# A change to a kernel

A Trainium2 kernel in raw Bass. Each change is traced through the code before it is run; then its result is given, and at the end why.

## The inputs

From the reference program:

~~~python
D_MODEL = 1024
BATCH = 1
SEQ = 1024
DEPTH = 1
MIX_DIM = D_MODEL
RWKV_HEADS = 8
RWKV_HEAD_DIM = 64
RWKV_DIM = RWKV_HEADS * RWKV_HEAD_DIM
LORA_W = 64
LORA_A = 64
LORA_G = 128
DIFF_HEADS = 4
DIFF_HEAD_DIM = 64
DIFF_DIM = DIFF_HEADS * 2 * DIFF_HEAD_DIM
RWKV_COLS = 3 * RWKV_DIM + LORA_W + LORA_A + LORA_G
DIFF_COLS = 3 * DIFF_DIM
IN_COLS = RWKV_COLS + DIFF_COLS
Q_BLOCK = 128
D_FF = 2816
CONV_WIDTH = 3
DECAY_SCALE = math.exp(-0.5)
RWKV_LN_EPS = 64e-5
NORM_EPS = 1e-6
SUBLN_EPS = 1e-5
NEG_INF = -1e30
CHUNK = 64
HEAD_DIM = 64
H_FOX = 8
H_CHK = 8
W_FOX = H_FOX * HEAD_DIM
W_CHK = H_CHK * HEAD_DIM
LEFT_CHUNKS = 8
MAX_REL = 128
N_REL = 2 * MAX_REL + 1
N_BRANCH = 2
D_FF_2 = 4 * D_MODEL
EPS = 1e-6
NEG = -1e30
N_IN = 3 * W_FOX + H_FOX + 3 * W_CHK + N_BRANCH * D_MODEL
SPLITS = tuple(np.cumsum([W_FOX, W_FOX, W_FOX, H_FOX, W_CHK, W_CHK, W_CHK]).tolist())
_drawn_inputs = setup_inputs
def setup_inputs(seed=0):
    out = dict(first_inputs(seed))
    for name, value in second_inputs(seed + 1).items():
        if name != "x":
            out[name + "_2"] = value
    return out
def setup_inputs(seed=0):
    import zlib
    import numpy as np
    out = dict(_drawn_inputs(seed))
    spreads = {}
    factors = {'k_k': 8.0,
     'ln_x_b': 5.452,
     'lambda_q1': 8.0,
     'conv_b': 3.24,
     'norm1_2': 8.0,
     'rel_bias_2': 3.632,
     'norm2_2': 4.076,
     'final_norm_2': 2.673}
    for name, (base, spread) in spreads.items():
        noise = np.random.default_rng([zlib.crc32(name.encode()), seed]).standard_normal(out[name].shape)
        drawn = base * np.exp(spread * noise) if base else spread * noise
        out[name] = __import__('jax').numpy.asarray(drawn.astype(out[name].dtype))
    for name, factor in factors.items():
        out[name] = (out[name] * factor).astype(out[name].dtype)
    return out
~~~

## The kernel

This version passes the check below. Parts that the changes do not touch are left out, as marked.

~~~python
import math
from contextlib import ExitStack
from dataclasses import dataclass
import numpy as np
import concourse.bass as bass
from concourse import mybir
F32 = mybir.dt.float32
F32R = mybir.dt.float32r
ALU = mybir.AluOpType
ACT = mybir.ActivationFunctionType
AX_X = mybir.AxisListType.X
P = 128
T = 1024
D = 1024
KT = D // P
# ... lines 16 to 22 left out
FF_TILES = D_FF // P
# ... lines 24 to 72 left out
TILE_ORDER = [0, 4, 1, 5, 2, 6, 3, 7]
LAST_ORDER = [0, 3, 4, 5, 6, 1, 2, 7]
DOWN_PRODUCTS = ["P2", "P1", "P5", "P6", "P3", "P7", "P4"]
DOWN_BANK = {"P2": 4, "P5": 4, "P3": 4, "P1": 0, "P6": 0, "P7": 0, "P4": 0}
DOWN_OPENS = ("P2", "P1", "P5")
DOWN_TO = {"P2": (0, 0), "P1": (0, 0), "P6": (0, 1), "P5": (1, 1), "P7": (1, 1), "P3": (0, 1), "P4": (1, 0)}
# ... lines 79 to 83 left out
class DownHome:
    f_raw: object
    f_lo: object
    f_hi: object
    d_hi: object
    d_raw: object
    d_lo: object
@dataclass
class Down:
# ... lines 93 to 102 left out
    homes: list
    later: list
    kept1: list
# ... lines 106 to 111 stand in the diff
    pairs: int
    before: int
# ... lines 114 to 117 left out
class Steps:
    def __init__(self, sem, names):
        self.sem, self.names, self.at = sem, names, 0
        self.index = {name: k for k, name in enumerate(names)}
        assert len(self.index) == len(names)
    def start(self, eng):
        eng.sem_inc(self.sem, len(self.names))
    def done(self, instruction, name):
        assert self.names[self.at % len(self.names)] == name, (name, self.names[self.at % len(self.names)])
        self.at += 1
        instruction.then_inc(self.sem, 1)
    def wait(self, eng, name, j):
        eng.wait_ge(self.sem, j * len(self.names) + (len(self.names) + self.index[name] + 1))
    def wait_last(self, eng, names, j):
        if names:
            self.wait(eng, max(names, key=self.index.get), j)
    def wait_iterations(self, eng, j):
        eng.wait_ge(self.sem, j * len(self.names) + len(self.names))
def build_program(nc, a, out):
    ctx = ExitStack()
    with ctx:
        base = 16512
        KB = 1024
        def at(name, offset_kb, shape, dt=F32):
            return nc.alloc_sbuf_tensor_at(name, shape, dt, offset=base + int(offset_kb * KB))
        def sem(name):
            return ctx.enter_context(nc.semaphore(name))
# ... lines 145 to 150 stand in the diff
        wraw = at("wraw", 80, [P, 2, KT, P])
        cols = at("cols", 204, [P, NCOLS])
        ident = at("ident", 205.25, [P, P])
        spread_even = at("spread_even", 205.75, [P, P])
        spread_odd = at("spread_odd", 207, [P, P])
        ones = at("ones", 207.5, [P, 32])
        headones = at("headones", 206.25, [P, P])
        small = at("small", 206.75, [P, 64])
        rstd = at("rstd", 144, [P, T])
        src = at("src", 184, [P, 2, T])
# ... lines 161 to 167 stand in the diff
        xin = at("xin", 112, [P, TT, D])
        shifted = at("shifted", 148, [P, T + 8])
# ... lines 170 to 243 left out
        ps = ctx.enter_context(nc.psum_tensor("ps", [P, 8, HALF], F32))
# ... lines 245 to 353 left out
        x_sq = sem("x_sq")
# ... lines 355 to 357 left out
        ss_done = sem("ss_done")
        stat_root = sem("stat_root")
        spread_set = sem("spread_set")
        spread_done = sem("spread_done")
        rstd_copied = sem("rstd_copied")
        rstd_ready = sem("rstd_ready")
# ... lines 364 to 373 left out
        def col(name, i, n=1):
            return cols[:, COL[name] + i:COL[name] + i + n]
        def col_at(name, i):
            return cols[:, bass.ds(COL[name] + i, 1)]
        def w_cols(w, col0, rows=D):
            return w[0:rows, bass.ds(col0, P)].rearrange("(k p) c -> p k c", p=P)
        def load_w(sp, n, s, source, first=False):
# ... lines 381 to 420 left out
        def square_act(act, q, tile, part=slice(0, T)):
            if q >= 2:
                act.wait_ge(ss_done, q - 1)
            nc.scalar.activation(sq[:, q % 2, part], tile, ACT.Square).then_inc(x_sq, 1)
        def square_halves(act, q, half, waits):
            act.wait_ge(ss_done, q - 1)
            for h, (done, count) in enumerate(waits):
                act.wait_ge(done, count)
                ins = nc.scalar.activation(sq[:, q % 2, h * HALF:(h + 1) * HALF], half(h), ACT.Square)
# ... lines 430 to 448 stand in the diff
            quarter_sums(ss, True, False)
            if summed < KT - 1:
                pe.wait_ge(x_sq, q + KT - 1)
                quarter_sums(sq[:, 0, :], False, False).then_inc(ss_done, 1)
            pe.wait_ge(x_sq, q + KT)
# ... lines 454 to 463 stand in the diff
            for w, half in ((spread_even, 0), (spread_odd, 1)):
                for r in range(2):
                    mm = nc.tensor.matmul(ps[:, 6 + r, half * T // 4:(half + 1) * T // 4], w[ROWS[r], :], root[ROWS[r], :],
# ... lines 467 to 475 stand in the diff
            act.wait_ge(spread_done, k + 1)
            nc.scalar.activation(rstd[:, :], spread, ACT.Copy).then_inc(rstd_copied, 1)
        def square_sum_dve(dve, q, part=ALL):
            dve.wait_ge(x_sq, q + 1)
            if q % KT == 0:
                if q:
                    dve.wait_ge(stat_root, q // KT)
                nc.vector.tensor_copy(ss[:, part], sq[:, q % 2, part]).then_inc(ss_done, 1)
            else:
                dve.wait_ge(ss_done, q)
                nc.vector.tensor_tensor(ss[:, part], ss[:, part], sq[:, q % 2, part], ALU.add).then_inc(ss_done, 1)
        def prep_act(act, r, q, gain, ready, part=ALL):
            kt, tile = r % KT, src_first[r % 4] if r < KT else src[:, r % 2, part]
            act.wait_ge(ready[0], ready[1])
            nc.scalar.activation(xh[:, kt, part], tile, ACT.Identity, scale=col(gain, kt)).then_inc(x_hi, 1)
            square_act(act, q, tile, part)
        def prep_dve(dve, r, q, gain, sums=False, part=ALL):
            kt, tile = r % KT, src_first[r % 4] if r < KT else src[:, r % 2, part]
            dve.wait_ge(x_hi, r + 1)
            nc.vector.scalar_tensor_tensor(out=xl[:, kt, part], in0=tile, scalar=col(gain, kt),
                                           in1=xh[:, kt, part].bitcast(F32), op0=ALU.mult, op1=ALU.subtract)\
                .then_inc(x_lo, 1)
            if sums:
# ... lines 499 to 511 stand in the diff
                return three_products(2 * t, wh[:, t, kt, :], wl[:, t, kt, :], xh[:, kt, :], xl[:, kt, :],
                                      kt == 0, kt == KT - 1)
            for kt in range(KT):
                square_sum_pe(pe, q0 + kt)
# ... lines 516 to 518 left out
                pe.wait_ge(x_lo, r0 + kt + 1)
# ... lines 520 to 541 left out
        ROWS = [slice(0, CHUNK), slice(CHUNK, P)]
# ... lines 543 to 545 left out
        pre_root = Steps(sem("pre_root"), ["ksq", "r0", "r1"])
# ... lines 547 to 569 left out
        out_act = Steps(sem("out_act"), ["square", "root", "ln0", "ln1", "hi"])
        out_dve = Steps(sem("out_dve"), ["sum", "mean", "center", "var", "rr", "norm", "gate0", "gate1"])
# ... lines 572 to 582 left out
        def prepare_pe(pe, j, what):
            mm = nc.tensor.matmul
            if what == "lora0" or what == "lora1":
                h = int(what[-1])
                half = slice(h * HALF, (h + 1) * HALF)
# ... lines 588 to 653 left out
        def level_pe(pe, j, l, what):
# ... lines 655 to 671 left out
            for b in range(NBLK):
                for hh in range(2):
                    for r in range(2):
                        of = 1 - r if crossed(l - 1, hh) else r
# ... lines 676 to 867 left out
        def prepare_act(act, j, what):
            if what[:4] == "lora":
                h = int(what[-1])
                half = slice(h * HALF, (h + 1) * HALF)
# ... lines 872 to 925 left out
        def ln_act(act, j):
            for h in range(2):
                out_pe.wait(act, f"tY{h}", j)
                out_act.done(fn_act(y_mix[:, h * HALF:(h + 1) * HALF], ps[:, out_bank(j) + 4 * h, :], ACT.Identity,
                                    bias=col("ln_x_b", j), scale=col("ln_x_w", j)), f"ln{h}")
# ... lines 931 to 1080 left out
            out_dve.done(nc.vector.tensor_reduce(y_mean[:, :, :], yb[:, :, :, :], AX_X, ALU.add), "sum")
# ... lines 1082 to 1418 left out
        def d1_program_act(act):
# ... lines 1420 to 1433 left out
            def scale(b, n):
# ... lines 1435 to 1442 left out
            def root(b):
# ... lines 1444 to 1505 left out
        def d1_program_dve(dve):
# ... lines 1507 to 1564 left out
            def shift(count=None):
                for u in shifts[:count]:
# ... lines 1567 to 1572 left out
                    else:
                        of = unshifted[u - 12]
# ... lines 1575 to 1684 left out
        PAIRS, FOX_PAIRS = 8, 4
# ... lines 1686 to 1725 left out
        TURN_BANK = turn_banks()
# ... lines 1727 to 1976 left out
        def turned_copy(eng, steps, b, n, m, g):
# ... lines 1978 to 1984 left out
            of = ps[:, TURN_BANK[b, n, m, g], 0:count * P].rearrange("p (k q) -> p k q", k=count)
# ... lines 1986 to 2132 left out
        def a2_loads(sp, b):
# ... lines 2134 to 2139 left out
            for to, of, m, to_half, of_half in ((qs2, qk_hi, 0, 0, 0), (qs2, qk_lo, 0, 1, 0), (qs2, qk_lo, 1, 0, 1),
# ... lines 2141 to 2143 left out
                sp.dma_start(to[ROWS[to_half], m, :].bitcast(F32), of[tile][ROWS[of_half], :]).then_inc(a2_loaded, 16)
# ... lines 2145 to 2148 left out
        def a2_bias_loads(sp, b):
            j = b % FOX_PAIRS
            for m in range(2):
                row = (cneg_d[2 * j + m:2 * j + m + 1, :] if b < FOX_PAIRS else rel_d[2 * j + m:2 * j + m + 1])
# ... lines 2153 to 2163 left out
        def a2_program_sp(sp):
# ... lines 2165 to 2178 left out
            for t in range(PAIRS - 1):
                for h in range(2):
                    sp.wait_ge(parked_stored[h], 32 * (t + 1))
                sp.dma_start(xh[:, t, :].bitcast(F32), parked[t, 0]).then_inc(park_loaded[t], 16)
                sp.dma_start(xl[:, t, :].bitcast(F32), parked[t, 1]).then_inc(park_loaded[t], 16)
# ... lines 2184 to 2186 left out
        down_done = sem("down_done")
# ... lines 2188 to 2217 left out
        g_loaded = [sem(f"g_loaded{s}") for s in range(4)]
        act2_stored = [sem(f"act2_stored{s}") for s in range(2)]
# ... lines 2220 to 2227 stand in the diff
        w7_act = Steps(sem("w7_act"), ["h01", "hA", "hB", "h6"])
        w7_dve = Steps(sem("w7_dve"), ["S1", "S2", "S3", "S4", "l01", "lA", "lB", "l6"])
# ... lines 2230 to 2242 left out
        def post_scale(dve, kt, part=ALL):
            by = spread if part == ALL else ps[:, 6, :]
            nc.vector.tensor_tensor(y[:, kt, part], y[:, kt, part], by, ALU.mult).then_inc(scaled, 1)
        def post_add(dve, k, kt, gain, r0, q0, part=ALL):
# ... lines 2247 to 2249 left out
            dve.wait_ge(x_lo, r0 + kt - 1)
            dve.wait_ge(x_sq, q0 + kt - 1)
            dve.wait_ge(src_stored[s], 16 * ((r0 + 8 * k + kt) // 2))
            nc.vector.scalar_tensor_tensor(out=src[:, s, part], in0=y[:, kt, part], scalar=col(gain, kt),
                                           in1=hres[:, s, part], op0=ALU.mult, op1=ALU.add).then_inc(added, 1)
        def post_norm(dve, k, post_gain, r0, q0, pre_gain, part=ALL):
            dve.wait_ge(spread_done, 2 * k + 2)
            post_scale(dve, 0, part)
            for kt in range(KT):
                post_add(dve, k, kt, post_gain, r0, q0, part)
# ... lines 2260 to 2263 left out
                else:
                    dve.wait_ge(added, KT * (k + 1))
# ... lines 2266 to 2273 stand in the diff
                if kt < KT - 1:
                    prep_act(act, r0 + kt, q0 + kt, pre_gain, (added, KT * k + kt + 1), part)
                else:
                    act.wait_ge(added, KT * (k + 1))
                    square_act(act, q0 + kt, src[:, kt % 2, part], part)
                ins = nc.scalar.activation(y[:, kt, part], src[:, kt % 2, part], ACT.Identity, scale=col(pre_gain, kt))
                if kt == KT - 1:
                    t7_act.done(ins, "raw")
                act.dma_start(residual[kt][:, part], src[:, kt % 2, part]).then_inc(src_stored[kt % 2], 16)
        def post_norm_loads(sp, k, part=ALL):
# ... lines 2284 to 2286 left out
            for kt in range(KT):
                if kt >= 2:
                    sp.wait_ge(added, KT * k + kt - 1)
                elif k:
                    h1_dve.wait(sp, f"r{KT - 2 + kt}", 0)
                sp.dma_start(hres[:, kt % 2, part], residual[kt][:, part]).then_inc(h_loaded[kt % 2], 16)
        def second_half_squares_act(act, m):
# ... lines 2294 to 2297 left out
            if m >= 2:
                h1_dve.wait(act, f"a{m - 2}", 0)
            h1_act.done(nc.scalar.activation(sq[:, m % 2, SECOND], y[:, m, SECOND], ACT.Square), f"q{m}")
        def second_half_sum_dve(dve, m):
            h1_act.wait(dve, f"q{m}", 0)
            if m == 0:
                dve.wait_ge(stat_root, 3)
                ins = nc.vector.tensor_copy(ss[:, SECOND], sq[:, 0, SECOND])
            else:
                h1_dve.wait(dve, f"a{m - 1}", 0)
                ins = nc.vector.tensor_tensor(ss[:, SECOND], ss[:, SECOND], sq[:, m % 2, SECOND], ALU.add)
            h1_dve.done(ins, f"a{m}")
# ... lines 2310 to 2324 stand in the diff
        def second_half_loads(sp, kt):
            if kt >= 2:
                h1_dve.wait(sp, f"r{kt - 2}", 0)
# ... lines 2328 to 2348 stand in the diff
            h1_act.done(nc.scalar.activation(xh[:, kt, SECOND], tile, ACT.Identity, scale=col("norm1_2", kt)), f"x{kt}")
# ... lines 2350 to 2364 stand in the diff
                    pe.wait_ge(down_added, down_added_by(down1, "P4", bank))
                half_tile(bank, u, kt, SECOND)
                if kt in after:
# ... lines 2368 to 2374 stand in the diff
                                      start=kt == 0 and k == 0, stop=kt == KT - 1 and k == 2)
# ... lines 2376 to 2382 stand in the diff
                pe.wait_ge(x_lo, 16 + kt + 1)
                mm = half_tile(0, 0, kt, FIRST)
                if 1 <= kt < KT - 1:
# ... lines 2386 to 2397 stand in the diff
        def down_weight_loads(d, i):
            return {"P5": 1 if d.tokens else 2, "P6": 1 if d.tokens else 0}.get(d.steps[i][0], 1)
        def down_loaded_by(d, i):
            s = i % 4
            whole = sum(16 * (1 + down_weight_loads(e, j)) for e in downs[:downs.index(d)] for j in range(s, len(e.steps), 4))
            return whole + sum(16 * (1 + down_weight_loads(d, j)) for j in range(s, i + 1, 4))
        def down_done_by(d, i, b=3):
            return 4 * (d.first + i) + b + 1
# ... lines 2406 to 2409 left out
        def down_weight(d, k, h, c):
            r = (k * sum(d.kts) + sum(d.kts[:c])) * P
            return d.weights[r:r + d.kts[c] * P, h * HALF:(h + 1) * HALF].rearrange("(k p) n -> p k n", p=P)
        def down_load(sp, d, i):
            name, c = d.steps[i]
            n, home, loaded = d.kts[c], down_home(d, i), g_loaded[i % 4]
            if name == "P4" and d.last:
                if c < 3:
                    sp.wait_ge(loaded, down_loaded_by(d, i - 4))
# ... lines 2419 to 2425 stand in the diff
                sp.wait_ge(loaded, down_loaded_by(d, i - 4))
                if name == "P1":
                    sp.wait_ge(down_done, down_done_by(d, i - 5))
            k = sum(d.kts[:c])
# ... lines 2430 to 2443 left out
        def down_sums_dve(dve, d, i):
# ... lines 2445 to 2451 left out
            if name == "P5":
                if d.tokens:
                    dve.wait_ge(down_done, down_done_by(d, d.steps.index(("P1", c))))
# ... lines 2455 to 2457 left out
            elif name == "P6":
# ... lines 2459 to 2461 left out
                else:
                    dve.wait_ge(down_done, down_done_by(d, d.steps.index(("P1", c))))
# ... lines 2464 to 2498 left out
                                          skip_group_check=True)
            return mm
# ... lines 2501 to 2512 stand in the diff
        def down_last_products(pe, d):
            last = len(d.steps) - 1
            for i in (last - 1, last):
                down_ready_pe(pe, d, i)
            for b in range(4):
                down_block(d, last - 1, b, False, False).then_inc(down_done, 1)
                down_block(d, last, b, False, True).then_inc(down_done, 1)
        def down_sum_done(eng, d, name, b):
            last = len(d.steps) - 1
            if name == "P4":
                eng.wait_ge(down_done, 4 * (d.first + last - 1) + 2 * (b + 1))
            else:
                eng.wait_ge(down_done, down_done_by(d, d.steps.index((name, len(d.kts) - 1)), b))
        def down_ends(d):
            return {i: name for i, (name, c) in enumerate(d.steps) if c == len(d.kts) - 1 and name != "P4"}
        def feature_add(dve, d, name, b):
            row, h = DOWN_TO[name]
            down_sum_done(dve, d, name, b)
            part, bank = y[:, 4 * row + b, h * HALF:(h + 1) * HALF], ps[:, DOWN_BANK[name] + b, :]
            if name in ("P2", "P6", "P5", "P4"):
                if name == "P4":
                    dve.wait_ge(x_sq, 24 + 4 + b + 1)
                ins = nc.vector.tensor_copy(part, bank)
            else:
                dve.wait_ge(down_added, down_added_by(d, {"P1": "P2", "P7": "P5", "P3": "P6"}[name], b))
                ins = nc.vector.tensor_tensor(part, bank, part, ALU.add)
            ins.then_inc(down_added, 1)
        def token_add(dve, d, name, b):
            row, h = DOWN_TO[name]
            down_sum_done(dve, d, name, b)
            part = yo[:, 4 * row + b, h * HALF:(h + 1) * HALF]
            bank, scale = ps[:, DOWN_BANK[name] + b, :], token_s2[:, 4 * row + b:4 * row + b + 1]
# ... lines 2545 to 2556 left out
        def first_half_squares_act(act, m):
            q, b = 24 + m, m % 4
            act.wait_ge(ss_done, q - 1)
            if m < 4:
                act.wait_ge(down_added, down_added_by(down1, "P1", b))
                tile = y[:, m, FIRST]
            else:
                down_sum_done(act, down1, "P4", b)
                tile = ps[:, DOWN_BANK["P4"] + b, :]
            nc.scalar.activation(sq[:, q % 2, FIRST], tile, ACT.Square).then_inc(x_sq, 1)
# ... lines 2567 to 2609 left out
        def last_token_add(dve):
            dve.wait_ge(gain_loaded, 16)
            for m in range(TT + 1):
                if 4 <= m < TT:
                    token_add(dve, down2, "P4", m - 4)
                if m:
                    t = m - 1
                    dve.wait_ge(out_stat, 2 * m)
                    nc.vector.reciprocal(token_rstd[:, t:t + 1], token_ss[:, t:t + 1]).then_inc(out_row, 1)
# ... lines 2619 to 2622 left out
        def token_roots_act(act):
            for m in range(TT):
                if m < 4:
                    act.wait_ge(rt_added, rt_added_by(KT - 1))
                else:
                    act.wait_ge(down_added, down_added_by(down2, "P4", m - 4))
# ... lines 2629 to 2631 left out
                nc.scalar.activation(token_ss[:, m:m + 1], token_ss[:, m:m + 1], ACT.Sqrt, bias=small[:, 0:1],
                                     scale=1.0 / D).then_inc(out_stat, 1)
        def homes(name, places):
            return [DownHome(at(f"{name}_fr{k}", h[0], TWO_HALF), at(f"{name}_fl{k}", h[0], TWO_HALF, F32R),
                             at(f"{name}_fh{k}", h[1], TWO_HALF, F32R), at(f"{name}_dh{k}", h[2], TWO_HALF, F32R),
                             at(f"{name}_dr{k}", h[3], TWO_HALF), at(f"{name}_dl{k}", h[3], TWO_HALF, F32R))
                    for k, h in enumerate(places)]
        kts1, kts2 = [2, 2, 2, 2, 2, 1], [2] * 8
        down1 = Down(down_steps(kts1), kts1, 0, 0, False, a["w_down"], act1_d,
                     {"P2": 0, "P3": 1, "P1": 2, "P5": 3, "P6": 4, "P7": 5, "P4": 6},
                     {"P2": (1, 0), "P1": (0, 0), "P5": (0, 1), "P7": (1, 1), "P3": (1, 0), "P4": (1, 1)}, ("P5", "P6", "P7", "P3"),
                     homes("h1", [(68, 164, 84, 76), (168, 100, 88, 96), (172, 92, 104, 176), (64, 80, 108, 72)]),
# ... lines 2644 to 2650 stand in the diff
                     homes("h2", [(76, 80, 84, 88), (68, 176, 120, 180), (92, 96, 104, 108), (72, 112, 116, 100)]), [],
                     [at(f"q1_{c}", 128 + 4 * c, TWO_HALF) for c in range(8)],
                     [at(f"q2_{c}", 160 + 4 * c if c < 4 else 168 + 4 * c, TWO_HALF) for c in range(8)], [])
        downs = [down1, down2]
        LAST1, TURNS = (d.steps.index(("P4", 0)) for d in downs)
        def x7_scale(act, k, ready):
            i, odd = k // 2, k % 2
            act.wait_ge(ready[0], ready[1])
            x7_act.done(nc.scalar.activation(x7_raw[i][:, odd:odd + 5:4, :],
                                             src[:, odd, :].rearrange("p (h n) -> p h n", h=2), ACT.Identity,
                                             scale=col("norm2_2", TILE_ORDER[k])), f"a{odd}")
# ... lines 2662 to 2676 left out
        def w7_load(sp, p):
# ... lines 2678 to 2680 left out
            else:
                p7_pe.wait(sp, "P4", PAIR0 + p - 2)
# ... lines 2683 to 2768 left out
        def pair_sums(dve, p, what):
            row, half, bank, part, name, copy, last = {
# ... lines 2771 to 2777 left out
        def pair_squares(dve, p, row):
            if p == 0:
                dve.wait_ge(src_stored[row], 16 * 20)
# ... lines 2781 to 2804 left out
        def token_sums(pe):
            pe.wait_ge(evac_done, U_UP2)
            pe.wait_ge(ss_done, 47)
            pe.wait_ge(x_sq, 48)
# ... lines 2809 to 2813 left out
        def token_scales(dve):
# ... lines 2815 to 2818 left out
            nc.vector.reciprocal(token_s2[:, :], token_s2[:, :]).then_inc(token_scaled, 1)
            dve.wait_ge(token_scaled, 2)
        T7_SUMS = {"T1": (0, 0, 1, 0, 0), "T3": (2, 4, 1, 0, 1), "T2": (1, 4, 1, None, 0), "T4": (3, 4, 0, None, 1)}
        def t7_sum(dve, j, name):
            to, left, half, right, of = T7_SUMS[name]
# ... lines 2824 to 2966 left out
        def r7_scale(dve, g, p, x):
# ... lines 2968 to 2972 left out
            row = "gv".index(x)
# ... lines 2974 to 2984 left out
        def ff1_tap(act, t, x):
# ... lines 2986 to 2991 left out
            ff1_act.done(nc.scalar.activation(cb[:, r, :], ub[:, r, 2:T + 2], ACT.Identity,
                                              scale=col("conv_w", 2 * 2 * FF_TILES + F1_TILE[t] + FF_TILES * r),
                                              bias=col("conv_b", F1_TILE[t] + FF_TILES * r)), f"c{x}")
# ... lines 2995 to 3245 left out
        def _(pool):
# ... lines 3247 to 3270 left out
            for h in range(2):
                rows = ROWS[h]
# ... lines 3273 to 3348 left out
        def _(act):
# ... lines 3350 to 3446 left out
            for i in range(3, LAST1 + 3):
# ... lines 3448 to 3450 left out
                elif i == LAST1:
                    root_table_act(act)
                    for m in range(4):
                        second_half_squares_act(act, m)
                        first_half_squares_act(act, m)
                elif i == LAST1 + 1:
                    for m in range(4, KT):
# ... lines 3458 to 3478 stand in the diff
            rstd_copy_act(act, 4)
            split_hi(act, U_QKV2 + 2, U_QKV2 % 2)
# ... lines 3481 to 3483 left out
            nc.scalar.activation(fa_abs[:, :], fa_abs[:, :], ACT.Exp, scale=-1.0).then_inc(fa_act, 1)
            act.wait_ge(fa_act, 2)
            nc.scalar.activation(fa_abs[:, :], fa_abs[:, :], ACT.Ln, bias=ones[0:FOX_HEADS, 0:1]).then_inc(fa_act, 1)
# ... lines 3487 to 3536 left out
            for k in range(KT):
# ... lines 3538 to 3546 left out
                act.dma_start(residual[TILE_ORDER[k]], src[:, odd, :]).then_inc(src_stored[odd], 16)
# ... lines 3548 to 3585 left out
        def _(pe):
# ... lines 3587 to 3591 left out
            nc.tensor.matmul(ps[:, 4, 0:1], spread_even[0:1, :], lam_dots[:, 2:3], start=True, stop=True).then_inc(lam_pe, 1)
# ... lines 3593 to 3637 left out
            e1_act.wait(pe, "c21", F1_PAIRS - 2)
            e1_dve.wait(pe, "c12", F1_PAIRS - 2)
            for i in range(len(down1.steps) - 2):
# ... lines 3641 to 3649 stand in the diff
                unit_products(pe, U_QKV2 + u, (U_QKV2 + u) % 2)
            for p in range(Q2_PAIRS):
                r7_products(pe, ring2, p)
# ... lines 3653 to 3666 left out
            for m in range(KT):
# ... lines 3668 to 3671 left out
                for kt in range(KT):
                    if m == 0 and kt < PAIRS - 1:
                        pe.wait_ge(park_loaded[kt], 64 if kt < HEADS1 else 32)
                    elif m == 0:
                        a2_dve.wait(pe, f"xl{PAIRS - 1}1", 0)
# ... lines 3677 to 3706 left out
        def _(dve):
# ... lines 3708 to 3711 left out
            for k, w in enumerate((spread_even, spread_odd)):
                nc.vector.memset(w[:, :], 0.0).then_inc(spread_set, 1)
                dve.wait_ge(spread_set, 3 * k + 1)
                for r in range(2):
                    row = 64 * r + 32 * k
                    nc.vector.memset(w[row:row + 1, :], 1.0).then_inc(spread_set, 1)
# ... lines 3718 to 3728 left out
            nc.vector.tensor_copy(small[:, 2:3], ps[:, 4, 0:1]).then_inc(lam_dve, 1)
            dve.wait_ge(cols_ready, 16)
            for kt in range(KT + 1):
                s = kt % 2
                if kt < KT:
                    dve.wait_ge(xt_done, kt + 1)
                    if kt >= 4:
                        dve.wait_ge(x_lo, kt - 3)
                        dve.wait_ge(x_sq, kt - 3)
# ... lines 3738 to 3819 left out
            for i in range(3, LAST1 + 2):
# ... lines 3821 to 3828 left out
                if i == LAST1:
                    for m in range(4):
                        second_half_sum_dve(dve, m)
                        square_sum_dve(dve, 24 + m, FIRST)
            second_half_sum_dve(dve, KT - 1)
# ... lines 3834 to 3855 stand in the diff
            dve.wait_ge(rstd_copied, 3)
            dve.wait_ge(mm_done, U_FA + 1)
# ... lines 3858 to 3863 left out
            nc.vector.tensor_scalar(fa[:, :], fa[:, :], small[0:FOX_HEADS, 5:6], None, ALU.add).then_inc(fa_dve, 1)
# ... lines 3865 to 3925 left out
            for k in range(KT):
# ... lines 3927 to 3930 left out
                if k >= 2:
                    dve.wait_ge(x_sq, 40 + k - 1)
                    x7_act.wait(dve, f"a{odd}", i - 1)
                nc.vector.tensor_tensor(src[:, odd, :], bank2(n % 2), hres2[:, odd, :], ALU.add).then_inc(evac_done, 1)
# ... lines 3935 to 4013 left out
~~~

## The check

Each version is built for the chip and then run in the instruction-level simulator with its race detector on. The run must end, and the outputs must be finite and agree with the reference within bounds. A version can fail by a data race, a semaphore race, a deadlock, NaN or inf, wrong values, a read of memory that it has not written, or a refusal by the build. The simulator fills memory that was never written with NaN and refuses most reads of bytes that still belong to an earlier tile.

## Change 1, to the kernel above

~~~diff
--- before.py
+++ after.py
@@ -106,6 +106,7 @@
     kept2: list
     last: list
 CHUNK = 64
+EIGHTH = T // 8
 @dataclass
 class Ring:
     first: int
@@ -145,6 +146,7 @@
         def dram(name, shape):
             return nc.dram_tensor(name, shape, F32, kind="Internal").ap()
         xh = at("xh", 0, [P, KT, T], F32R)
+        xraw = at("xraw", 0, [P, KT, T])
         xl = at("xl", 32, [P, KT, T], F32R)
         wh = at("wh", 64, [P, 2, KT, P], F32R)
         wl = at("wl", 72, [P, 2, KT, P], F32R)
@@ -161,7 +163,7 @@
         src_first = [src[:, 0, :], src[:, 1, :], at("src2", 157, [P, T])[:, :], at("src3", 161, [P, T])[:, :]]
         sq = at("sq", 192, [P, 2, T])
         ss = at("ss", 200, [P, T])
-        root1 = at("root1", 144, [P, T // 4])
+        root1 = at("root1", 144, [P, EIGHTH])
         sq1 = at("sq1", 32, [P, KT, T])
         root = at("root", 200, [P, T // 4])
         y = at("y", 112, [P, KT, T])
@@ -430,19 +432,30 @@
             ins.then_inc(x_sq, 1)
         STAT_BANK = 4
         HALF_BANK = 5
+        FIRST_COLS, SECOND_COLS = slice(0, EIGHTH), slice(EIGHTH, 2 * EIGHTH)
         QUARTERS = [slice(32 * q, 32 * q + 32) for q in range(4)]
         QUARTER_TOKENS = [slice(q * T // 4, (q + 1) * T // 4) for q in range(4)]
         ALL, FIRST, SECOND = slice(0, T), slice(0, HALF), slice(HALF, T)
-        def quarter_sums(of, start, stop, quarters=(0, 1, 2, 3), bank=STAT_BANK):
-            for q in quarters:
-                mm = nc.tensor.matmul(ps[QUARTERS[q], bank, 0:T // 4], ones[:, :], of[:, QUARTER_TOKENS[q]],
+        def half_sums(of, start, stop, bank, to):
+            for j in range(4):
+                mm = nc.tensor.matmul(ps[QUARTERS[j], bank, to], ones[:, :], of[:, j * EIGHTH:(j + 1) * EIGHTH],
                                       start=start, stop=stop)
             return mm
-        def square_sum_pe(pe, q, quarters=(0, 1, 2, 3)):
+        def quarter_sums(of, start, stop):
+            for q in range(4):
+                mm = nc.tensor.matmul(ps[QUARTERS[q], STAT_BANK, 0:T // 4], ones[:, :], of[:, QUARTER_TOKENS[q]],
+                                      start=start, stop=stop)
+            return mm
+        def square_sum_pe(pe, q):
             if q and q % KT == 0:
                 pe.wait_ge(stat_root, q // KT)
             pe.wait_ge(x_sq, q + 1)
-            quarter_sums(sq[:, q % 2, :], q % KT == 0, q % KT == KT - 1, quarters).then_inc(ss_done, 1)
+            quarter_sums(sq[:, q % 2, :], q % KT == 0, q % KT == KT - 1).then_inc(ss_done, 1)
+        def first_half_square_sum_pe(pe, q):
+            if q % KT == 0:
+                pe.wait_ge(stat_root, q // KT)
+            pe.wait_ge(x_sq, q + 1)
+            half_sums(sq[:, q % 2, FIRST], q % KT == 0, q % KT == KT - 1, STAT_BANK, FIRST_COLS).then_inc(ss_done, 1)
         def post_sums_pe(pe, q, summed=KT - 1):
             pe.wait_ge(stat_root, q // KT)
             pe.wait_ge(ss_done, q + summed)
@@ -454,10 +467,10 @@
             quarter_sums(sq[:, 1, :], False, True).then_inc(ss_done, 1)
         def first_half_sums_pe(pe, q):
             pe.wait_ge(ss_done, q + KT - 2)
-            quarter_sums(ss, True, False, (0, 1), HALF_BANK)
+            half_sums(ss[:, FIRST], True, False, HALF_BANK, FIRST_COLS)
             for m in (KT - 2, KT - 1):
                 pe.wait_ge(x_sq, q + m + 1)
-                quarter_sums(sq[:, m % 2, :], False, m == KT - 1, (0, 1), HALF_BANK).then_inc(ss_done, 1)
+                half_sums(sq[:, m % 2, FIRST], False, m == KT - 1, HALF_BANK, FIRST_COLS).then_inc(ss_done, 1)
         spread = bank2(3)
         def spread_pe(pe, k):
             pe.wait_ge(rstd_ready, k + 1)
@@ -467,9 +480,9 @@
                                           start=True, stop=True)
             mm.then_inc(spread_done, 1)
         def spread_half_pe(of, half):
-            rows = ROWS[half]
-            for w, part in ((spread_even, 0), (spread_odd, 1)):
-                mm = nc.tensor.matmul(ps[:, 6 + half, part * T // 4:(part + 1) * T // 4], w[rows, :], of[rows, :],
+            for j in range(4):
+                w, rows = (spread_even, spread_odd)[j % 2], ROWS[j // 2]
+                mm = nc.tensor.matmul(ps[:, 6 + half, j * EIGHTH:(j + 1) * EIGHTH], w[rows, :], of[rows, :],
                                       start=True, stop=True)
             return mm
         def rstd_copy_act(act, k):
@@ -499,13 +512,13 @@
                 square_sum_dve(dve, q)
         def apart(eng):
             eng.sem_inc(marks, 1)
-        def stat_root_act(act, k, rows=slice(0, P), bank=STAT_BANK):
+        def stat_root_act(act, k, bank=STAT_BANK, part=slice(0, T // 4)):
             act.wait_ge(ss_done, KT * (k + 1))
-            nc.scalar.activation(root[rows, :], ps[rows, bank, 0:T // 4], ACT.Sqrt, bias=small[rows, 0:1], scale=1.0 / D)\
+            nc.scalar.activation(root[:, part], ps[:, bank, part], ACT.Sqrt, bias=small[:, 0:1], scale=1.0 / D)\
                 .then_inc(stat_root, 1)
-        def stat_reciprocal(dve, k, rows=slice(0, P)):
+        def stat_reciprocal(dve, k, part=slice(0, T // 4)):
             dve.wait_ge(stat_root, k + 1)
-            nc.vector.reciprocal(root[rows, :], root[rows, :]).then_inc(rstd_ready, 1)
+            nc.vector.reciprocal(root[:, part], root[:, part]).then_inc(rstd_ready, 1)
         def paced_units(pe, n, s, r0, q0, k):
             def products(u, kt):
                 t = (s + u) % 2
@@ -2220,8 +2233,9 @@
         h1_act = Steps(sem("h1_act"), [f"q{m}" for m in range(KT)] + ["root"] +
                        [f"{x}{kt}" for kt in range(KT) for x in "xs"])
         h1_dve = Steps(sem("h1_dve"), [f"a{m}" for m in range(KT)] + ["rec"] +
-                       [f"{x}{kt}" for kt in range(KT) for x in "mrl"])
-        h1_pe = Steps(sem("h1_pe"), ["sum", "spread"] + [f"p{kt}" for kt in range(KT)])
+                       ["m0", "r0"] + [f"{x}{k}" for kt in range(1, KT) for x, k in (("m", kt), ("r", kt), ("l", kt - 1))] +
+                       [f"l{KT - 1}"])
+        h1_pe = Steps(sem("h1_pe"), ["sum", "spread", "p3", "p7"])
         s1_dve = Steps(sem("s1_dve"), ["T1", "T3", "T2", "T4"])
         x7_act = Steps(sem("x7_act"), ["a0", "h0", "a1", "h1", "h23", "h456"])
         x7_dve = Steps(sem("x7_dve"), ["T1", "x0", "T2", "T4", "x1", "T3", "x23", "x456"])
@@ -2266,8 +2280,8 @@
                     dve.wait_ge(x_hi, r0 + kt)
                     nc.vector.tensor_scalar(xh[:, kt, part], src[:, kt % 2, part], col(pre_gain, kt), None, ALU.mult)\
                         .then_inc(x_hi, 1)
-                if k and kt == 0:
-                    h1_pe.wait(dve, f"p{KT - 1}", 0)
+                if k and kt % 4 == 0:
+                    h1_pe.wait(dve, f"p{kt + 3}", 0)
                 prep_dve(dve, r0 + kt, q0 + kt, pre_gain, part=part)
         def post_norm_act(act, k, r0, q0, pre_gain, part=ALL):
             for kt in range(KT):
@@ -2310,15 +2324,14 @@
         def second_half_sums_pe(pe):
             pe.wait_ge(down_added, down_added_by(down1, "P3"))
             h1_dve.wait(pe, f"a{KT - 1}", 0)
-            h1_pe.done(quarter_sums(ss, True, True, (2, 3)), "sum")
+            h1_pe.done(half_sums(ss[:, SECOND], True, True, STAT_BANK, FIRST_COLS), "sum")
         def second_half_root_act(act):
             h1_pe.wait(act, "sum", 0)
-            rows = ROWS[1]
-            h1_act.done(nc.scalar.activation(root1[rows, :], ps[rows, STAT_BANK, 0:T // 4], ACT.Sqrt,
-                                             bias=small[rows, 0:1], scale=1.0 / D), "root")
+            h1_act.done(nc.scalar.activation(root1[:, :], ps[:, STAT_BANK, FIRST_COLS], ACT.Sqrt,
+                                             bias=small[:, 0:1], scale=1.0 / D), "root")
         def second_half_reciprocal_dve(dve):
             h1_act.wait(dve, "root", 0)
-            h1_dve.done(nc.vector.reciprocal(root1[ROWS[1], :], root1[ROWS[1], :]), "rec")
+            h1_dve.done(nc.vector.reciprocal(root1[:, :], root1[:, :]), "rec")
         def second_half_spread_pe(pe):
             h1_dve.wait(pe, "rec", 0)
             h1_pe.done(spread_half_pe(root1, 1), "spread")
@@ -2328,21 +2341,29 @@
             else:
                 sp.wait_ge(src_stored[kt], 16 * 8)
             sp.dma_start(hres[:, kt % 2, SECOND], residual[kt][:, SECOND]).then_inc(h_loaded[kt % 2], 16)
-        def second_half_dve(dve, kt):
+        def second_half_row_dve(dve, kt):
             s = kt % 2
             if kt == 0:
                 h1_pe.wait(dve, "spread", 0)
             h1_dve.done(nc.vector.tensor_tensor(y[:, kt, SECOND], y[:, kt, SECOND], ps[:, 7, :], ALU.mult), f"m{kt}")
             h1_dve.wait(dve, f"m{kt}", 0)
+            if kt >= 2:
+                h1_dve.wait(dve, f"l{kt - 2}", 0)
+                h1_act.wait(dve, f"s{kt - 2}", 0)
             dve.wait_ge(h_loaded[s], 16 * (4 + kt // 2 + 1))
             dve.wait_ge(src_stored[s], 16 * ((16 + kt) // 2))
             h1_dve.done(nc.vector.scalar_tensor_tensor(
                 out=src[:, s, SECOND], in0=y[:, kt, SECOND], scalar=col("ln_ffn_post", kt), in1=hres[:, s, SECOND],
                 op0=ALU.mult, op1=ALU.add), f"r{kt}")
+        def second_half_lo_dve(dve, kt):
             h1_act.wait(dve, f"x{kt}", 0)
             h1_dve.done(nc.vector.scalar_tensor_tensor(
-                out=xl[:, kt, SECOND], in0=src[:, s, SECOND], scalar=col("norm1_2", kt),
+                out=xl[:, kt, SECOND], in0=src[:, kt % 2, SECOND], scalar=col("norm1_2", kt),
                 in1=xh[:, kt, SECOND].bitcast(F32), op0=ALU.mult, op1=ALU.subtract), f"l{kt}")
+        def second_half_dve(dve, kt):
+            second_half_row_dve(dve, kt)
+            if kt:
+                second_half_lo_dve(dve, kt - 1)
         def second_half_act(act, kt):
             tile = src[:, kt % 2, SECOND]
             h1_dve.wait(act, f"r{kt}", 0)
@@ -2350,15 +2371,14 @@
             nc.scalar.activation(y[:, kt, SECOND], tile, ACT.Identity, scale=col("norm1_2", kt))
             h1_act.done(nc.scalar.activation(sq1[:, kt, FIRST], tile, ACT.Square), f"s{kt}")
             act.dma_start(residual[kt][:, SECOND], tile).then_inc(src_stored[kt % 2], 16)
+        def second_half_square_sums(pe, kts):
+            for kt in kts:
+                h1_act.wait(pe, f"s{kt}", 0)
+                mm = half_sums(sq1[:, kt, FIRST], kt == 0, kt == KT - 1, STAT_BANK, SECOND_COLS)
+            h1_pe.done(mm, f"p{kts[-1]}")
         def second_half_products(pe, u, bank, after):
             for kt in range(KT):
                 h1_dve.wait(pe, f"l{kt}", 0)
-                if u == 0:
-                    h1_act.wait(pe, f"s{kt}", 0)
-                    for q in (2, 3):
-                        mm = nc.tensor.matmul(ps[QUARTERS[q], STAT_BANK, 0:T // 4], ones[:, :],
-                                              sq1[:, kt, (q - 2) * T // 4:(q - 1) * T // 4], start=kt == 0, stop=kt == KT - 1)
-                    h1_pe.done(mm, f"p{kt}")
                 if kt == 0:
                     pe.wait_ge(w_lo, U_FA + u + 1)
                     pe.wait_ge(evac_done, U_FA + u - 1)
@@ -2368,7 +2388,11 @@
                     after[kt](pe)
         def first_half_spread_pe(pe):
             pe.wait_ge(rstd_ready, 4)
-            spread_half_pe(root, 0).then_inc(spread_done, 1)
+            spread_half_pe(root[:, FIRST_COLS], 0).then_inc(spread_done, 1)
+        def both_halves_spread_pe(pe):
+            pe.wait_ge(rstd_ready, 5)
+            spread_half_pe(root[:, FIRST_COLS], 0)
+            spread_half_pe(root[:, SECOND_COLS], 1).then_inc(spread_done, 1)
         def half_tile(bank, u, kt, part):
             for w, x, k in ((wh, xh, 0), (wh, xl, 1), (wl, xh, 2)):
                 mm = nc.tensor.matmul(ps[:, bank, :], w[:, u, kt, :], x[:, kt, part],
@@ -2376,7 +2400,7 @@
             return mm
         def first_half_units(pe):
             for kt in range(KT):
-                square_sum_pe(pe, 32 + kt, (0, 1))
+                first_half_square_sum_pe(pe, 32 + kt)
                 if kt == 0:
                     for b in (0, 2):
                         pe.wait_ge(down_added, down_added_by(down1, "P4", b))
@@ -2386,12 +2410,12 @@
                     half_tile(2, 1, kt - 1, FIRST)
             mm.then_inc(mm_done, 1)
             half_tile(2, 1, 6, FIRST)
-            spread_pe(pe, 4)
+            both_halves_spread_pe(pe)
             half_tile(2, 1, 7, FIRST).then_inc(mm_done, 1)
         def down_home(d, i):
             name, c = d.steps[i]
             if name == "P4" and d.last:
-                return d.last[c % 3]
+                return d.last[c if c < 4 else c - 4]
             return (d.later if d.later and i >= 4 else d.homes)[i % 4]
         def down_kts(d, i):
             return d.kts[d.steps[i][1]]
@@ -2419,7 +2443,7 @@
                     sp.wait_ge(down_done, down_done_by(d, d.steps.index(("P6", len(d.kts) - 1))))
                     sp.wait_ge(g_sum, down_sums_by(d, d.steps.index(("P7", (0, 0, 4)[c]))))
                 else:
-                    sp.wait_ge(down_done, down_done_by(d, i - 3))
+                    sp.wait_ge(down_done, down_done_by(d, i - 4))
             elif i >= 8 or (i >= 4 and not d.later):
                 sp.wait_ge(down_done, down_done_by(d, i - 4))
             elif i >= 4:
@@ -2501,12 +2525,12 @@
         def down_ready_pe(pe, d, i):
             g_dve.wait(pe, "f", d.first + i)
             g_pool.wait(pe, "d", d.first + i)
-        def down_products(pe, d, i, half_way=None):
+        def down_products(pe, d, i, between={}):
             name, c = d.steps[i]
             down_ready_pe(pe, d, i)
             for b in range(4):
-                if b == 2 and half_way is not None:
-                    half_way(pe)
+                if b in between:
+                    between[b](pe)
                 if c == 0 and name in DOWN_BEFORE:
                     pe.wait_ge(down_added, down_added_by(d, DOWN_BEFORE[name], b))
                 down_block(d, i, b, c == 0 and name in DOWN_OPENS, c == len(d.kts) - 1).then_inc(down_done, 1)
@@ -2644,7 +2668,9 @@
                      homes("l1", [(16, 20, 24, 28), (32, 36, 40, 44), (48, 52, 56, 60), (0, 4, 8, 12)]),
                      [at(f"k1_{c}", 88 + 4 * c, TWO_HALF) for c in range(6)],
                      [at(f"k2_{c}", 156 + 4 * c, TWO_HALF) for c in range(6)],
-                     homes("e1", [(156, 160, 164, 168), (172, 176, 180, 88), (92, 96, 100, 104)]))
+                     homes("e1", [(156, 160, 164, 168), (172, 176, 180, 88), (92, 96, 100, 104)]) +
+                     [DownHome(xraw[:, 0:2, FIRST], xh[:, 0:2, FIRST], xh[:, 2:4, FIRST], xh[:, 4:6, FIRST],
+                               xraw[:, 6:8, FIRST], xh[:, 6:8, FIRST])])
         down2 = Down(down_steps(kts2), kts2, len(down1.steps), 4 * len(kts1), True, a["w_down_2"], act2_d,
                      {"P1": 0, "P7": 1, "P2": 2, "P4": 3, "P5": 4, "P6": 5, "P3": 6},
                      {"P2": (1, 0), "P1": (0, 0), "P5": (0, 1), "P7": (0, 0), "P3": (1, 1), "P4": (1, 0)}, ("P5", "P6", "P7", "P4"),
@@ -3458,21 +3484,20 @@
                         second_half_squares_act(act, m)
             second_half_root_act(act)
             down_hi_act(act, down1, LAST1 + 3)
-            for kt in (0, 1):
+            for kt in (0, 1, 2):
                 second_half_act(act, kt)
             down_hi_act(act, down1, LAST1 + 4)
-            for kt in (2, 3):
+            for kt in (3, 4):
                 second_half_act(act, kt)
             down_hi_act(act, down1, LAST1 + 5)
-            for kt in (4, 5):
-                second_half_act(act, kt)
-            for m in (4, 5):
-                first_half_squares_act(act, m)
+            second_half_act(act, 5)
+            first_half_squares_act(act, 4)
             second_half_act(act, 6)
+            first_half_squares_act(act, 5)
+            second_half_act(act, 7)
             for m in (6, 7):
                 first_half_squares_act(act, m)
-            stat_root_act(act, 3, ROWS[0], HALF_BANK)
-            second_half_act(act, 7)
+            stat_root_act(act, 3, HALF_BANK, FIRST_COLS)
             post_norm_act(act, 1, 16, 32, "norm1_2", FIRST)
             stat_root_act(act, 4)
             split_hi(act, U_FA + 2, U_FA % 2)
@@ -3641,9 +3666,11 @@
                 if i == len(down1.kts):
                     e1_act.wait(pe, "c21", F1_PAIRS - 1)
                     e1_dve.wait(pe, "c12", F1_PAIRS - 1)
-                down_products(pe, down1, i, {LAST1 + 1: second_half_sums_pe, LAST1 + 2: second_half_spread_pe}.get(i))
+                down_products(pe, down1, i, {0: second_half_sums_pe, 2: second_half_spread_pe} if i == LAST1 + 1 else {})
             down_last_products(pe, down1)
-            second_half_products(pe, 0, 1, {2: lambda pe: first_half_sums_pe(pe, 24), 6: first_half_spread_pe})
+            second_half_products(pe, 0, 1, {
+                2: lambda pe: first_half_sums_pe(pe, 24), 3: lambda pe: second_half_square_sums(pe, range(0, 4)),
+                5: first_half_spread_pe, 7: lambda pe: second_half_square_sums(pe, range(4, KT))})
             second_half_products(pe, 1, 3, {})
             first_half_units(pe)
             for u in range(1, Q2_FIRST):
@@ -3834,22 +3861,23 @@
             down_prepare_dve(dve, down1, LAST1 + 2)
             second_half_reciprocal_dve(dve)
             down_prepare_dve(dve, down1, LAST1 + 3)
-            for kt in (0, 1):
+            for kt in (0, 1, 2):
                 second_half_dve(dve, kt)
             down_prepare_dve(dve, down1, LAST1 + 4)
-            for kt in (2, 3):
+            for kt in (3, 4):
                 second_half_dve(dve, kt)
             down_prepare_dve(dve, down1, LAST1 + 5)
-            for kt in (4, 5):
+            for kt in (5, 6):
                 second_half_dve(dve, kt)
-            for b in range(2):
-                feature_add(dve, down1, "P4", b)
-                square_sum_dve(dve, 28 + b, FIRST)
-            second_half_dve(dve, 6)
+            feature_add(dve, down1, "P4", 0)
+            square_sum_dve(dve, 28, FIRST)
+            second_half_dve(dve, 7)
+            feature_add(dve, down1, "P4", 1)
+            square_sum_dve(dve, 29, FIRST)
+            second_half_lo_dve(dve, 7)
             for b in (2, 3):
                 feature_add(dve, down1, "P4", b)
-            stat_reciprocal(dve, 3, ROWS[0])
-            second_half_dve(dve, 7)
+            stat_reciprocal(dve, 3, FIRST_COLS)
             post_norm(dve, 1, "ln_ffn_post", 16, 32, "norm1_2", FIRST)
             stat_reciprocal(dve, 4)
             t7_sum(dve, 1, "T1")
~~~

### Trace

1. Hunks in order.
 - EIGHTH = 128.
 - `xraw`, an F32 alias of `xh` at 0 KB.
 - `root1` becomes [P,128] at 144 KB.
 - `half_sums`: four 128-token sums, one per 32-partition quadrant, into FIRST_COLS (0:128) or SECOND_COLS (128:256) of bank 4 or 5.
 - `spread_half_pe` goes over j = 0..3 into bank 6+half.
 - `stat_root_act` and `stat_reciprocal` take columns instead of rows.
 - `h1_dve` and `h1_pe` get new step lists; `post_norm` waits p3/p7.
 - `second_half_dve` splits into row and lo parts.
 - `second_half_square_sums` replaces the inline sums.
 - `both_halves_spread_pe` replaces `spread_pe(pe, 4)`.
 - `down_home` gains a fourth e1 home inside `xh` FIRST, and the load wait becomes i-4.
 - `down_products` takes a dict; the ACT, DVE and PE programs are reordered.

2. Fourth home. `kts1` has 6 chunks, so P4 has c = 0..5 with homes 0,1,2,3,0,1. With seven products LAST1 = 36, so c=3 is step 39. Could its load land on live bytes? The home covers the FIRST halves of `xh` rows 0..7, at 0 to 32 KB. The l1 homes there are l1[0] (16..32 KB, step 32) and l1[3] (0..16 KB, step 35). The load waits `down_done_by(d, i - 4)`, step 35, and matmuls complete in program order. c=4 waits step 36 (home 0), and c=5 waits step 37 (home 1). All three agree with the new map.

3. Neighbours of that home. `second_half_act` writes `xh[:, kt, SECOND]`, the other 2 KB of each row. `post_norm_act` writes FIRST only after `added`, which follows spread_done 4, issued after the last P4 matmul. The matmul-side fields are F32R and the raw ones F32, as in `homes`. The bytes are disjoint or ordered.

4. h1_dve order. The list is m0 r0, m1 r1 l0, m2 r2 l1, ..., m7 r7 l6, l7. `second_half_dve(kt)` emits m, r, then l(kt-1), and the final `second_half_lo_dve(dve, 7)` emits l7. The assertion in `Steps.done` is met.

5. Is a src slot overwritten early? Row kt=2 writes slot 0. It waits l0 and s0, and `src_stored[0]` at 16*((16+2)//2) = 144. The unsignalled `y` activation of row 0 sits before s0 on ScalarE, a strict FIFO. Rows 5 and 7 have the same waits on l3/s3 and l5/s5. The slot is covered.

6. Is there a cycle between ACT and DVE at the end? DVE runs rows 5 and 6; lo5 needs x5, which ACT makes after hi(LAST1+5). `feature_add` 0 needs x_sq 29, from squares(4) after act(5). Row 7 follows; lo6 needs x6, from act(6), whose r6 is done. `feature_add` 1 needs x_sq 30, from squares(5), which follows act(6) and needs ss_done 28. lo7 needs x7, from act(7), whose r7 is done. Squares(6) and (7) need ss_done 29 and 30, from sums 28 and 29. No cycle appears there.

7. Can the PE hang? At LAST1+1, b=0, `second_half_sums_pe` needs a7 and P3 added. At b=2 the spread needs "rec", which DVE issues after `down_prepare_dve(LAST1 + 2)`. The c=2 load uses fresh home 2; the rest of that prepare routine is left out. Later, kt=2 runs `first_half_sums_pe` (ss_done 30 to 32) and kt=5 waits rstd_ready 4, given after `feature_add` 3. Bank 1 needs P4 b=1 added, which does not need the PE at that point. No printed line closes a loop.

8. Shared statistic bank. Could `start` in FIRST_COLS wipe SECOND_COLS? SECOND_COLS accumulates kt 0..3 and then 4..7, with no other start in bank 4 between, since `first_half_spread_pe` uses bank 6. It ends before `first_half_units` starts FIRST_COLS at q=32. The Trainium skill's PSUM page says the first-matmul flag clears bits over the bank and quadrants, not data, so the finished sums stay. `stat_root_act(act, 4)` reads columns 0:256 after ss_done 40, which comes after both. `root` lies over `ss[:, 0:256]`, and ss_done 32 orders its first write after the PE's read. The values agree.

9. sq1 against xl. `prep_dve` writes `xl[:, kt, FIRST]`, the bytes of `sq1[:, kt, FIRST]`. kt=0 waits p3 (rows 0..3), and kt=4 waits p7 (rows 4..7). Every row is covered.

10. Spread values. `spread_even` has ones at rows 0 and 64, and `spread_odd` at 32 and 96. j selects row 32j, the quadrant holding eighth j, and writes columns j*128. The numbers are right.

11. Spread banks. Which row tiles write which bank? Before, `rows = ROWS[half]` wrote only bank 6+half, and `spread_pe` pairs `ps[:, 6 + r` with `w[ROWS[r]`, so each bank had one 64-row tile. Now j=0,1 use partitions 0..63 and j=2,3 partitions 64..127, all into `ps[:, 6 + half, ...]` over all 128 partitions. Could queue order close this? The Trainium skill's TensorE page says matmuls on different row groups run concurrently, starting about 4 ns apart. Its PSUM page says different row tiles may not access one bank at the same time, that software must synchronise them, and that two such writes of one tiling mode in one bank × quadrant raise a collision. Between j=1 (rows 0..63) and j=2 (rows 64..127) there is no wait. In `second_half_spread_pe` both write bank 7, quadrants 0..3; `first_half_spread_pe` repeats it in bank 6, and `both_halves_spread_pe` in each bank. Nothing printed orders the pair.

12. Weighing. Homes, step lists, semaphore counts and accumulation flags close. The fault left is the unsynchronised pair of row tiles in one PSUM bank, first met at the second-half spread during step LAST1+1, on every run. The values would be right if the simulator ran matmuls one at a time, so the uncertainty is whether its detector applies the row-tile rule. The forecast is a PSUM bank conflict.

Verdict before the run: it fails with a data race (chance of passing: 45 in 100).

### Result

The version failed with a data race.

~~~text
PsumBankConflict: PSUM bank conflict (core 0): PE WRITE(ps) and the earlier PE WRITE(ps) both use PSUM bank 7, partitions 0-31, and nothing orders them: the earlier instruction is PE instruction #8699 and engine PE is only synchronized with PE instructions through #8685. PSUM collision: two Tensor Engine matmuls from different row tiles (stationary operands at SBUF partitions 0 and 64, tiling mode 64x128) write the same PSUM bank quadrant (partitions 0-127 and 0-127) without ordering. The PE array runs different row tiles of one tiling mode concurrently; on trn2 this is NRT error 1004 (PSUM_COLLISION) at 4 or more fp32 columns per matmul and silently wrong sums at 1-2 columns.
Prior Instruction I-15978 :  PE Matmult out=[dt.float32@ps_set+3712:[[4096, 128], [1, 128]]] in=[dt.float32@root1_68_set:[[128, 64], [1, 128]], dt.float32@spread_odd_58_set:[[128, 64], [1, 128]]] start_tensor_calc=True stop_tensor_calc=True tile_size=(64, 128) tile_position=(0, 0) 
Current Instruction I-15979 :  PE Matmult out=[dt.float32@ps_set+3840:[[4096, 128], [1, 128]]] in=[dt.float32@root1_68_set+8192:[[128, 64], [1, 128]], dt.float32@spread_even_57_set+8192:[[128, 64], [1, 128]]] start_tensor_calc=True stop_tensor_calc=True tile_size=(64, 128) tile_position=(64, 0) 
~~~

## Trying a fix

Step 11 found this: the two row tiles are `spread_half_pe`'s j=1 (`spread_odd`, position 0, `ps+3712`) and j=2 (`spread_even`, position 64, `ps+3840`), columns 128 and 256 of bank 7. PE #8699 is ordered only through #8685. A counted wait before j=2 covers all three callers.

~~~diff
--- before.py
+++ after.py
@@ -362,4 +362,5 @@
         spread_set = sem("spread_set")
         spread_done = sem("spread_done")
+        spread_rows = sem("spread_rows")
         rstd_copied = sem("rstd_copied")
         rstd_ready = sem("rstd_ready")
@@ -480,9 +481,13 @@
                                           start=True, stop=True)
             mm.then_inc(spread_done, 1)
-        def spread_half_pe(of, half):
+        def spread_half_pe(pe, of, half, count):
             for j in range(4):
                 w, rows = (spread_even, spread_odd)[j % 2], ROWS[j // 2]
+                if j == 2:
+                    pe.wait_ge(spread_rows, count)
                 mm = nc.tensor.matmul(ps[:, 6 + half, j * EIGHTH:(j + 1) * EIGHTH], w[rows, :], of[rows, :],
                                       start=True, stop=True)
+                if j == 1:
+                    mm.then_inc(spread_rows, 1)
             return mm
         def rstd_copy_act(act, k):
@@ -2335,5 +2340,5 @@
         def second_half_spread_pe(pe):
             h1_dve.wait(pe, "rec", 0)
-            h1_pe.done(spread_half_pe(root1, 1), "spread")
+            h1_pe.done(spread_half_pe(pe, root1, 1, 1), "spread")
         def second_half_loads(sp, kt):
             if kt >= 2:
@@ -2389,9 +2394,9 @@
         def first_half_spread_pe(pe):
             pe.wait_ge(rstd_ready, 4)
-            spread_half_pe(root[:, FIRST_COLS], 0).then_inc(spread_done, 1)
+            spread_half_pe(pe, root[:, FIRST_COLS], 0, 2).then_inc(spread_done, 1)
         def both_halves_spread_pe(pe):
             pe.wait_ge(rstd_ready, 5)
-            spread_half_pe(root[:, FIRST_COLS], 0)
-            spread_half_pe(root[:, SECOND_COLS], 1).then_inc(spread_done, 1)
+            spread_half_pe(pe, root[:, FIRST_COLS], 0, 3)
+            spread_half_pe(pe, root[:, SECOND_COLS], 1, 4).then_inc(spread_done, 1)
         def half_tile(bank, u, kt, part):
             for w, x, k in ((wh, xh, 0), (wh, xl, 1), (wl, xh, 2)):
~~~

The j=1 matmul raises `spread_rows`, and matmuls finish in program order, so the wait before j=2 covers j=0 as well. The calls run in the order second half, first half, both halves, giving counts 1 to 4. Earlier writes of the other row tile are ordered through DVE and `rstd_ready`. PE waits only on its own earlier work, so no cycle arises. The risks are one more semaphore and a later fault that the first one hid. Chance of passing: 80 in 100.

The patched version passed the check.

The run confirms that the pair is now ordered and that counts 1 to 4 end without deadlock; it was not run on a chip. The patch cures the fault. The cause's "PE #8699 is ordered only through #8685" misreads: #8699 is the earlier matmul, and PE is synchronized through #8685. The forecast's "through DVE and `rstd_ready`" misses `second_half_spread_pe`, which waits `rec`, and leans on left-out lines.

## Why change 1 failed

The deciding rule stands in the message and on the Trainium skill's PSUM page: different row tiles of one tiling mode must not write one bank × quadrant unordered, here even in disjoint columns. Before the change, `rows = ROWS[half]` gave each bank a single 64-row tile per spread, so no such pair existed. A chip would be harmed too: at 128 fp32 columns the message and the PSUM page give error 1004 (not run).

The trace in hindsight. Step 11 decided it, by asking which row tiles write which bank and then looking for a wait. The result settles step 12's doubt whether the detector applies the row-tile rule. The repeats in `first_half_spread_pe` and `both_halves_spread_pe` were not reached by the failing run; the patched version orders all of them. Steps 2 and 7 leaned on left-out lines, the step list from `down_steps` and the body of `down_prepare_dve`. The patched version's pass agrees with their closings in the simulator, since it keeps those lines.

To carry over. When a change gathers matmuls from different row tiles of one tiling mode into one quadrant of a PSUM bank, check wherever the row tile changes that a semaphore wait, direct or through another engine, or an explicit drain orders the later writes after the earlier ones; queue order and disjoint columns do not separate them.
